# A change to a kernel

A Trainium2 kernel in raw Bass. Each change is traced through the code before it is run; then its result is given, and at the end why.

## The inputs

From the reference program:

~~~python
D_MODEL = 1024
BATCH = 1
SEQ = 128
DEPTH = 2
DEC_BATCH = 1
DEC_SEQ = 128
PAST_LEN = 128
GRID_W = 64
D_CONV = 512
N_HEADS = 8
HEAD_DIM = 64
V_DIM = 2 * HEAD_DIM
ATTN_W = N_HEADS * V_DIM
AXIS_DIM = HEAD_DIM // 2
ROPE_BASE = 10000.0
Q_BLOCK = 128
D_FF = 2816
N_EXPERTS = 8
TOP_K = 2
D_FF_EXPERT = 1408
N_DENSE = (DEPTH + 1) // 2
N_MOE = DEPTH // 2
ALPHA = (2 * DEPTH) ** 0.25
BETA = (8 * DEPTH) ** -0.25
LN_EPS = 1e-5
D_IN = 3 * D_CONV + 3 * ATTN_W + 2 * D_MODEL
IN_SPLITS = [D_CONV, 2 * D_CONV, 3 * D_CONV, 3 * D_CONV + ATTN_W, 3 * D_CONV + 2 * ATTN_W,
             3 * D_CONV + 3 * ATTN_W, 3 * D_CONV + 3 * ATTN_W + D_MODEL]
kernel_name = 'hybrid_diffusion_conv_diffattn_step'
_drawn_inputs = setup_inputs
def setup_inputs(seed: int = 0) -> dict:
    key = jax.random.key(seed)
    ks = iter(jax.random.split(key, 40))
    def nrm(shape, scale):
        return jax.random.normal(next(ks), shape, jnp.float32) * scale
    d = D_MODEL
    return {
        'x_prompt': nrm((BATCH, SEQ, d), 1.0),
        'x_sample': nrm((DEC_BATCH, DEC_SEQ, d), 1.0),
        'cache_k': nrm((DEC_BATCH, DEPTH, N_HEADS, PAST_LEN, V_DIM), 1.0),
        'cache_v': nrm((DEC_BATCH, DEPTH, N_HEADS, PAST_LEN, V_DIM), 1.0),
        'c': nrm((DEC_BATCH, d), 1.0),
        'c_ctx': nrm((d,), 1.0),
        'ln_in_g': 1.0 + nrm((d,), 0.02),
        'ln_in_b': nrm((d,), 0.02),
        'ada_w': nrm((DEPTH, d, 6 * d), 0.5 * d ** -0.5),
        'ada_b': nrm((DEPTH, 6 * d), 0.02),
        'w_in': nrm((DEPTH, d, D_IN), d ** -0.5),
        'conv_w': nrm((DEPTH, 3, D_CONV), 0.5),
        'conv_b': nrm((DEPTH, D_CONV), 0.02),
        'w_conv_out': nrm((DEPTH, D_CONV, d), D_CONV ** -0.5),
        'lam_q1': nrm((DEPTH, HEAD_DIM), 0.1),
        'lam_k1': nrm((DEPTH, HEAD_DIM), 0.1),
        'lam_q2': nrm((DEPTH, HEAD_DIM), 0.1),
        'lam_k2': nrm((DEPTH, HEAD_DIM), 0.1),
        'subln_g': 1.0 + nrm((DEPTH, V_DIM), 0.02),
        'w_attn_out': nrm((DEPTH, ATTN_W, d), ATTN_W ** -0.5),
        'w_out': nrm((DEPTH, d, d), BETA * d ** -0.5),
        'ln1_g': 1.0 + nrm((DEPTH, d), 0.02),
        'ln1_b': nrm((DEPTH, d), 0.02),
        'ln2_g': 1.0 + nrm((DEPTH, d), 0.02),
        'ln2_b': nrm((DEPTH, d), 0.02),
        'ffn_w_gate': nrm((N_DENSE, d, D_FF), d ** -0.5),
        'ffn_w_up': nrm((N_DENSE, d, D_FF), d ** -0.5),
        'ffn_w_down': nrm((N_DENSE, D_FF, d), BETA * D_FF ** -0.5),
        'moe_router': nrm((N_MOE, d, N_EXPERTS), d ** -0.5),
        'moe_w_gate': nrm((N_MOE, N_EXPERTS, d, D_FF_EXPERT), d ** -0.5),
        'moe_w_up': nrm((N_MOE, N_EXPERTS, d, D_FF_EXPERT), d ** -0.5),
        'moe_w_down': nrm((N_MOE, N_EXPERTS, D_FF_EXPERT, d), BETA * D_FF_EXPERT ** -0.5),
    }
def setup_inputs(seed=0):
    import zlib
    import numpy as np
    out = dict(_drawn_inputs(seed))
    spreads = {}
    factors = {'ln_in_b': 2.677,
     'conv_b': 31.312,
     'lam_q1': 7.013,
     'lam_k1': 8.0,
     'lam_q2': 6.765,
     'lam_k2': 8.0,
     'subln_g': 39.687,
     'ln_in_g': 2.774}
    for name, (base, spread) in spreads.items():
        noise = np.random.default_rng([zlib.crc32(name.encode()), seed]).standard_normal(out[name].shape)
        drawn = base * np.exp(spread * noise) if base else spread * noise
        out[name] = __import__('jax').numpy.asarray(drawn.astype(out[name].dtype))
    for name, factor in factors.items():
        out[name] = (out[name] * factor).astype(out[name].dtype)
    return out
~~~

## The kernel

This version passes the check below. Parts that the changes do not touch are left out, as marked.

~~~python
import math
from contextlib import ExitStack
import concourse.bass as bass
from concourse import mybir
F32 = mybir.dt.float32
F32R = mybir.dt.float32r
ALU = mybir.AluOpType
ACT = mybir.ActivationFunctionType
AX_X = mybir.AxisListType.X
P = 128
D = 1024
KD = D // P
T = 128
G = 2
DEPTH = 2
# ... lines 16 to 24 left out
COL = 512
D_IN = 6656
IN_BLOCKS = D_IN // COL
ADA_BLOCKS = 6 * D // COL
QUAD = 4
FIRST = 4
FIRST_POS = 3
GROUPS = [(i, i + 1) for i in range(FIRST)] + [(4 * i, 4 * i + 4) for i in range(1, 4)] + [(16, 18), (18, 20), (20, 22), (22, 24)]
LN_GROUP = {1: 7, 2: 8}
ROWS_AT = (0, 1, 0, 1, 0, 1, 1, 1, 1, 0, 1)
LATE = 22
# ... lines 36 to 41 left out
PARTS = 4
# ... lines 43 to 46 left out
JOBS = HEADS * G
IDLE = 8
PASSES = NE + 3
B_GB, B_GC, B_U, B_Q, B_K, B_V, B_GCONV, B_GATTN = 0, 1, 2, 3, 5, 7, 9, 11
# ... lines 51 to 54 left out
def program(nc, a, out):
    with ExitStack() as ctx:
# ... lines 57 to 72 left out
        ident = sb("ident", [P, P])
        ada_rows = sb("ada_rows", [P, 2, COL])
        ada_sums = sb("ada_sums", [P, 4, G * QUAD])
        cond = sb("cond", [P, G, KD])
        cond_st = sb("cond_st", [P, KD, 32 + G * (QUAD - 1)])
# ... lines 78 to 105 left out
        before = sb("before", [P, P])
# ... lines 107 to 117 left out
        bank = [ctx.enter_context(nc.psum_tensor(f"bank{i}", [P, COL], F32)) for i in range(8)]
# ... lines 119 to 121 left out
        flat = work[:, :, :].rearrange("p b n -> p (b n)")
        xhat_at = [flat[:, b * 1024:(b + 2) * 1024].rearrange("p (g d) -> p g d", g=G) for b in (B_GB, B_V, B_GCONV, B_V)]
        modulated = flat[:, B_Q * 1024:(B_Q + 2) * 1024].rearrange("p (g k t) -> p g k t", g=G, k=KD)
        gate_bc = [[flat[:, b * 1024:(b + 1) * 1024] for b in bs] for bs in ((B_K, B_K + 1), (B_U, B_GATTN + 1))]
        h = flat[:, B_GCONV * 1024:B_GCONV * 1024 + G * FF].rearrange("p (g f) -> p g f", g=G)
        tokens = flat[:, B_K * 1024:(B_K + 2) * 1024].rearrange("p (g d) -> p g d", g=G)
        raw_xT = tokens.rearrange("p g (k t) -> p g k t", t=T)
        slot_no = cache[:, 0, 0, :]
        last_terms = cache[:, 0, 3:3 + 2 * G, :].rearrange("p (i g) t -> p i g t", i=2)
        last_sel, last_selT = cache[:, 1, 0:G, :], cache[:, 1, G:2 * G, :]
        first_sel = cache[:, 0, 1:1 + G, :]
        x_slot, y_slot = tokens[:, 0, :], tokens[:, 1, :]
        best_y = [flat[:, b * 1024:(b + 2) * 1024].rearrange("p (g d) -> p g d", g=G) for b in (B_Q, B_V)]
        att = flat[:, B_GATTN * 1024:(B_GATTN + 2) * 1024]
        e_buf = att[:, 0:1024].rearrange("p (b s k) -> p b s k", b=2, s=2)
        p_buf = att[:, 1024:1536].rearrange("p (b k) -> p b k", b=2)
        pT_buf = att[:, 1536:2048].rearrange("p (b k) -> p b k", b=2)
        first_rows = flat[:, 12288:12288 + 3 * P]
        vec_rows, bias_rows, c_rows = (flat[:, 12288 + i * P:12288 + (i + 1) * P] for i in range(3))
        ln_gb = [flat[:, b * 1024:(b + 2) * 1024].rearrange("p (w d) -> p w d", w=2) for b in (B_GCONV, 0, 0, 0, 0)]
        rope_t = flat[:, B_U * 1024:(B_U + 1) * 1024]
        sq = lamv[:, 0:2, :].rearrange("p a d -> p (a d)")
        def blk(b, g):
            return work[:, b, g * COL:(g + 1) * COL]
        def four(b):
            return b[:, :].rearrange("p (k t) -> p k t", t=T)
        def conv_res(c):
            return work[:, B_U, c * G * T:(c + 1) * G * T].rearrange("p (g t) -> p g t", g=G)
# ... lines 150 to 158 stand in the diff
            return (bank[0], bank[1]) if pos % 2 == 0 else (bank[6], bank[7])
        def head_of(j):
            return 4 * (j // 8) + j % 4
        def lam_init(l):
            return 0.8 - 0.6 * math.exp(-0.3 * l)
        def head(b0, j):
            return work[:, b0 + j // 8, (j % 8) * VD:(j % 8 + 1) * VD]
        raw_in = [[sem(f"raw_in{i}_{u}") for u in range(2)] for i in range(SLOTS)]
        hi_done = sem("hi_done")
        lo_done = sem("lo_done")
        parts_free = sem("parts_free")
        in_out0 = sem("in_out0")
        in_out1 = sem("in_out1")
        ld_vec, ld_small, ld_lam = sem("ld_vec"), sem("ld_small"), sem("ld_lam")
        ld_x = [sem("ld_x0"), sem("ld_x1")]
        ld_first = sem("ld_first")
        early_in = [sem(f"early_in{i}") for i in range(3)]
        unit_in = [[sem(f"unit_in{i}{j}") for j in range(PARTS // 2)] for i in range(FIRST_POS)]
        rows_clear, turned_kept, first_coef, first_act, first_dve, first_hi, first_ok = (
            sem(n) for n in ("rows_clear", "turned_kept", "first_coef", "first_act", "first_dve", "first_hi", "first_ok"))
        ld_c, ld_cache, ld_ln = sem("ld_c"), sem("ld_cache"), sem("ld_ln")
        stored, kv_kept = sem("stored"), sem("kv_kept")
        ident_ok, const_ok = sem("ident_ok"), sem("const_ok")
        pool_s, dve_s, act_s = sem("pool_s"), sem("dve_s"), sem("act_s")
        c_t, silu_ok, cond_zero, ada_sum, ada_out = (
            sem(n) for n in ("c_t", "silu_ok", "cond_zero", "ada_sum", "ada_out"))
        vec_t, vec_ok = sem("vec_t"), sem("vec_ok")
# ... lines 186 to 188 left out
        xhat_t, mod_act, mod_dve, mod_hi, mod_ok = (sem(n) for n in ("xhat_t", "mod_act", "mod_dve", "mod_hi", "mod_ok"))
# ... lines 190 to 200 left out
        spare = [ada_rows[:, 0, :], ada_rows[:, 1, :], qkT[:, :, :].rearrange("p y n -> p (y n)")[:, 0:COL],
# ... lines 202 to 216 left out
        xt_t, xt_ok, mask_ok, pos_mm, plan_ok, rows_ok = (sem(n) for n in ("xt_t", "xt_ok", "mask_ok", "pos_mm", "plan_ok", "rows_ok"))
# ... lines 218 to 258 left out
        def quad_done(l, tick):
            ends = [h for h in halves_at(l, tick) if h + 1 == 2 * GROUPS[group_of(h // (2 * QUAD))][1]]
# ... lines 261 to 275 left out
        late_halves = range(2 * LATE, 2 * DEPTH * ADA_BLOCKS)
        EMPTY_AT = [Q_LAYER * SLOTS + 2 * i + 1 for i in range(len(early) + len(late_halves))]
# ... lines 278 to 312 left out
        FULL = (COL, 4)
# ... lines 314 to 325 left out
        def multiplied(eng, q, s, unit=PARTS - 1):
# ... lines 327 to 441 left out
        def _(pool):
# ... lines 443 to 449 left out
            then(pool.memset(ident[:, :], 0.0))
            then(pool.affine_select(out=ident[:, :], in_=ident[:, :], compare_op=ALU.not_equal, fill=1.0, base=0,
# ... lines 452 to 492 left out
            for l in range(DEPTH):
# ... lines 494 to 509 left out
                pool.dma_start(gate_rows[2 * l:2 * l + gates].rearrange("n g (k d) -> k n g d", d=P),
                               ada_rows[0:KD, 0, 0:gates * G * P].rearrange("k (n g d) -> k n g d", n=gates, d=P)).then_inc(gate_kept, 16)
# ... lines 512 to 528 left out
            def late_load(i):
                n, half = divmod(late_halves[i], 2)
                k = 4 // len(late_home[i])
                for at, tile in enumerate(late_home[i]):
                    r0 = (half * 4 + at * k) * P
# ... lines 534 to 540 left out
            for g in range(G):
                pool.wait_ge(xt_ok, 2 * G)
                for i in range(2):
                    pool.indirect_dma_start(x_rows, bass.IndirectOffsetOnAxis(ap=row_no[:, i, g:g + 1], axis=0),
                                            tokens[:, g, :], None).then_inc(x_sent, 16)
            pool.wait_ge(gate_row, DEPTH + 1)
            pool.dma_start(gate_rows[3].rearrange("g (k d) -> k g d", d=P),
                           ada_rows[0:KD, 0, G * P:2 * G * P].rearrange("k (g d) -> k g d", d=P)).then_inc(gate_kept, 16)
# ... lines 549 to 566 left out
        def _(act):
# ... lines 568 to 572 left out
            def hi(q, s, units=range(PARTS), kind=FULL):
                for unit in units:
                    at, n = cut(kind, unit)
                    r, half, turn = ring(q, s, unit // 2)
                    if unit % 2 == 0:
                        act.wait_ge(raw_in[r][half], turn * 16)
                    act.wait_ge(parts_free, q * (PARTS * SLOTS) + (PARTS * s + unit + 1))
                    at += half * 2 * UNIT
                    nc.scalar.activation(w_hi[:, unit, 0:n], raw[:, r, at:at + n], ACT.Copy).then_inc(hi_done, 1)
# ... lines 582 to 584 left out
            def ln_scale(n, g):
# ... lines 586 to 588 left out
                for half in range(2):
                    at = slice(half * COL, (half + 1) * COL)
                    nc.scalar.activation(xhat_at[n][:, g, at], x[:, g, at], ACT.Identity, bias=nmr[:, g:g + 1], scale=rstd[:, g:g + 1])\
                        .then_inc(xhat_ok, 1)
            def modulate(n, g, half=0):
                act.wait_ge(xhat_t, 2 * (G * n + g) + half + 1)
                for k in range(4 * half, 4 * half + 4):
                    ins = nc.scalar.activation(modulated[:, g, k, :], bank[4 * g + half][:, k % 4 * T:(k % 4 + 1) * T], ACT.Identity,
                                               bias=modB[:, n, k, g:g + 1], scale=modA[:, n, k, g:g + 1])
                ins.then_inc(mod_act, 1)
            def modulated_hi(n, g, half):
                act.wait_ge(mod_act, G * (n - 1) + g + 1)
                if half:
                    act.wait_ge(mod_dve, G * (n - 1) + g + 1)
                at = slice(4 * half, 4 * half + 4)
                nc.scalar.activation(xT_hi[:, at, g, :], modulated[:, g, at, :], ACT.Copy).then_inc(mod_hi, 1)
            def to_next(n, q):
                if n % 2:
                    nc.scalar.activation(sd[:, G:G + 1], eps_c[:, 0:1], ACT.Sqrt)
                hi(q, 0, (0,))
                ln_std(n, 0)
                ln_scale(n, 0)
                act.wait_ge(coef_ok, n)
                modulate(n, 0)
                for half in range(2):
                    modulated_hi(n, 0, half)
                hi(q, 0, (1, 2, 3))
                ln_std(n, 1)
                ada_copy(LN_GROUP[n])
                ln_scale(n, 1)
                modulate(n, 1)
                for half in range(2):
                    modulated_hi(n, 1, half)
            def raw_turned_kept(i):
                act.wait_ge(raw_t, i + 1)
                nc.scalar.activation(raw_xT[:, i // 2, i % 2 * 4:i % 2 * 4 + 4, :], four(bank[4 + i]), ACT.Copy).then_inc(raw_kept, 1)
# ... lines 625 to 631 stand in the diff
            def to_experts(n, q):
                nc.scalar.activation(sd[:, G:G + 1], eps_c[:, 0:1], ACT.Sqrt)
                hi(q, 0, (0,))
                ln_std(n, 0)
                ln_scale(n, 0)
                hi(q, 0, (1,))
                for i in range(2 * G):
                    raw_turned_kept(i)
                ln_std(n, 1)
                act.wait_ge(coef_ok, n)
                modulate(n, 0)
                ln_scale(n, 1)
                modulate(n, 1)
                token_half(0, 0)
# ... lines 646 to 654 stand in the diff
                nc.scalar.activation(rs[:, 2, :], rs[:, 2, :], ACT.Exp).then_inc(r_exp, 1)
                act.sem_inc(y_sent, 16)
            def ada_copy(i):
# ... lines 658 to 664 stand in the diff
                nc.scalar.activation(ada_rows[0:KD, 0, at], bank[0][0:KD, at], ACT.Copy).then_inc(gate_row, 1)
            def expert(q, ec, last):
                for j in range(PER_EXPERT):
                    nq, ns, n = q + (j + 1) // SLOTS, (j + 1) % SLOTS, (KINDS + [FULL])[j + 1]
                    ahead = j < PER_EXPERT - 1 or not last
                    if ahead:
                        hi(nq, ns, (0, 1), n)
                    if j in (2, 4, 6):
                        c = j // 2 - 1
                        k0, k1 = DOWN[c]
                        act.wait_ge(hT_t, ec * CHUNKS + (c + 1))
                        for g in range(G):
                            ins = nc.scalar.activation(hT_hi[:, k0:k1, g, :],
                                                       bank[2 + g][:, 0:(k1 - k0) * T].rearrange("p (k t) -> p k t", t=T),
                                                       ACT.Copy)
                        ins.then_inc(hT_hi_ok, 1)
                    if ahead:
                        hi(nq, ns, (2, 3), n)
                    if j in (0, 2, 4):
                        n = WIDE[j // 2]
                        multiplied(act, q + j // SLOTS, j % SLOTS)
                        for g in range(G):
                            ins = nc.scalar.activation(h[:, g, j // 2 * COL:j // 2 * COL + n], bank[g][:, 0:n], ACT.Silu)
                        ins.then_inc(g_silu, 1)
            def gathered(p):
                for i in range(2):
                    act.wait_ge(gx_t, p + 1)
                    nc.scalar.activation(xT_hi[:, 4 * i:4 * i + 4, 0, :], four(bank[i]), ACT.Copy).then_inc(gx_hi, 1)
            def one_pass(q, p, last, first=False):
                for j in range(PER_EXPERT):
                    nq, ns, n = q + (j + 1) // SLOTS, (j + 1) % SLOTS, (PASS_KINDS + [FULL])[j + 1]
                    ahead = j < PER_EXPERT - 1 or not last
                    if j in (5, 6, 7):
# ... lines 698 to 700 left out
                        nc.scalar.activation(hT_hi[:, k0:k1, 0, :], bank[4 + c % 2][:, 0:(k1 - k0) * T].rearrange("p (k t) -> p k t", t=T),
                                             ACT.Copy).then_inc(hT_hi_ok, 1)
                    if ahead:
                        hi(nq, ns, (0, 1), n)
                    if j == 4 and first:
                        act.wait_ge(gate_t, DEPTH + 1)
                        nc.scalar.activation(ada_rows[0:KD, 0, G * P:2 * G * P], bank[5][0:KD, 0:G * P], ACT.Copy).then_inc(gate_row, 1)
                    if j == 2 and last:
                        act.wait_ge(back_t, 1)
                        nc.scalar.activation(last_selT, bank[5][:, 0:G * P].rearrange("p (g t) -> p g t", g=G), ACT.Copy)\
# ... lines 711 to 713 left out
                    if j == 8:
# ... lines 715 to 719 left out
                        nc.scalar.activation(y_slot[:, 0:COL], bank[6][:, :], ACT.Copy).then_inc(y_ok, 1)
                    if ahead:
                        hi(nq, ns, (2, 3), n)
                    if j == 7 and last:
                        for g in range(G):
                            act.wait_ge(y_in[0][g], 16)
                            nc.scalar.activation(best_y[0][:, g, :], best_y[0][:, g, :], ACT.Copy, scale=rs[:, 3, g:g + 1])\
                                .then_inc(y_gated, 1)
                    if j == 8:
                        multiplied(act, q + j // SLOTS, j % SLOTS)
                        nc.scalar.activation(y_slot[:, COL:2 * COL], bank[7][:, :], ACT.Copy).then_inc(y_ok, 1)
# ... lines 731 to 751 left out
            at = G * (QUAD - 1)
            nc.scalar.activation(cond_st[:, :, at:at + G], cond[:, :, :].rearrange("p g k -> p k g"), ACT.Copy).then_inc(silu_ok, 1)
            def first_unit_hi(n):
# ... lines 755 to 762 left out
                nc.scalar.activation(w_hi[:, n % PARTS, :], raw[:, r, c0:c0 + UNIT], ACT.Copy).then_inc(hi_done, 1)
            def first_modulated(i):
# ... lines 765 to 767 left out
                for k in range(2 * i, 2 * i + 2):
                    ins = nc.scalar.activation(modulated[:, 0, k, :], modulated[:, 0, k, :], ACT.Identity,
                                               bias=modB[:, 0, k, 0:1], scale=modA[:, 0, k, 0:1])
                ins.then_inc(first_act, 1)
                for g, done in enumerate((first_act, first_dve)):
                    act.wait_ge(done, i + 1)
                    nc.scalar.activation(xT_hi[:, ks, g, :], modulated[:, g, ks, :], ACT.Copy).then_inc(first_hi, 1)
# ... lines 775 to 781 left out
            for l in range(DEPTH):
                q0 = turn0[l]
                def evacuated(pos, as_is=False):
# ... lines 785 to 789 left out
                    if b < B_GCONV:
                        if b == B_GB:
                            act.wait_ge(x_ok, 2 * l + 1)
                        nc.scalar.activation(blk(b, 0), banks[0][:, :], ACT.Copy).then_inc(in_out0, 1)
                    elif as_is:
                        for g, kept in enumerate((in_out0, in_out1)):
                            nc.scalar.activation(blk(b, g), banks[g][:, :], ACT.Copy).then_inc(kept, 1)
# ... lines 797 to 799 left out
                def conv_part(c):
                    act.wait_ge(conv_f, KC * l + c + 1)
                    nc.scalar.activation(hT_hi[:, c, :, :], conv_res(c), ACT.Copy).then_inc(conv_hi, 1)
                def qk_kept(j):
# ... lines 804 to 807 left out
                    nc.scalar.activation(qkT[:, j % 2, 0:n], bank[QK][:, 0:n], ACT.Copy).then_inc(j_qkT, 1)
# ... lines 809 to 823 left out
                def heads_std(half):
                    act.wait_ge(j_sq, JOBS * l + JOBS // 2 * (half + 1))
                    at = slice(JOBS // 2 * half, JOBS // 2 * (half + 1))
                    nc.scalar.activation(osd[:, at], osq[:, at], ACT.Sqrt, bias=eps_c[:, 0:1], scale=1.0 / VD).then_inc(osd_ok, 1)
                def heads_turned(some):
                    for i in some:
                        act.wait_ge(oT_t, 4 * l + i + 1)
                        k0 = 4 - 4 * (i // 2)
                        nc.scalar.activation(hT_hi[:, k0:k0 + 4, i % 2, :], four(bank[i % 2]), ACT.Copy,
                                             scale=sublng[:, l:l + 1]).then_inc(oT_hi, 1)
                def merged_turned(l, some):
                    for i in some:
                        act.wait_ge(m_t, 4 * l + i + 1)
                        nc.scalar.activation(xT_hi[:, 4 * (i // 2):4 * (i // 2) + 4, i % 2, :], four(bank[i % 2]), ACT.Copy)\
                            .then_inc(m_hi, 1)
                for tick in ticks(l):
# ... lines 840 to 844 left out
                    hi(*slot(l, pos + 1), (unit,))
# ... lines 846 to 866 left out
                hi(q0, 2, (0, 1))
                heads_turned((0, 1))
                hi(q0, 2, (2, 3))
                heads_turned((2, 3))
                hi(q0 + 1, 0)
                gates_in_rows(l)
                hi(q0 + 1, 1, (0, 1, 2))
                merged_turned(l, (0, 1))
                hi(q0 + 1, 1, (3,))
                hi(q0 + 1, 2, (0, 1))
# ... lines 877 to 879 left out
                else:
                    act.wait_ge(slot_mm, 1)
                    nc.scalar.activation(slot_no, bank[2][:, P:2 * P], ACT.Copy)
                    nc.scalar.activation(r_sums[:, :, :, :].rearrange("p w g e -> p (w g e)"), bank[2][:, 0:2 * G * NE], ACT.Copy)\
                        .then_inc(slot_ok, 1)
                hi(q0 + 1, 2, (2, 3))
# ... lines 886 to 892 left out
                else:
# ... lines 894 to 904 left out
                    nc.scalar.activation(before[:, :], ident[:, :], ACT.Copy, scale=rstd[:, 0:1]).then_inc(diag_ok, 1)
                    for half in range(2):
                        act.wait_ge(fin_mm, half + 1)
                        nc.scalar.activation(x[:, 0, half * COL:(half + 1) * COL], bank[4 + half][:, :], ACT.Copy).then_inc(fin_ok, 1)
        @block.vector
        def _(dve):
# ... lines 911 to 916 left out
            def lo(q, s, units=range(PARTS), kind=FULL):
                for unit in units:
                    at, n = cut(kind, unit)
                    r, half, _ = ring(q, s, unit // 2)
                    dve.wait_ge(hi_done, q * (PARTS * SLOTS) + (PARTS * s + unit + 1))
                    at += half * 2 * UNIT
                    V.tensor_tensor(w_lo[:, unit, 0:n], raw[:, r, at:at + n], w_hi[:, unit, 0:n].bitcast(F32),
# ... lines 924 to 934 left out
            def modulate(n, g):
                dve.wait_ge(xhat_t, 2 * (G * n + g + 1))
                for k in range(4, KD):
                    ins = V.tensor_scalar(modulated[:, g, k, :], bank[4 * g + 1][:, (k - 4) * T:(k - 3) * T],
                                          modA[:, n, k, g:g + 1], modB[:, n, k, g:g + 1], ALU.mult, ALU.add)
                ins.then_inc(mod_dve, 1)
            def modulated_rests(n, g, half):
                dve.wait_ge(mod_hi, 2 * (G * (n - 1) + g) + half + 1)
                at = slice(4 * half, 4 * half + 4)
                V.tensor_tensor(xT_lo[:, at, g, :], modulated[:, g, at, :], xT_hi[:, at, g, :].bitcast(F32), ALU.subtract)\
                    .then_inc(mod_ok, 1)
            def residual_norm(n, q):
# ... lines 947 to 951 left out
                def added(g, half):
                    at = slice(half * COL, (half + 1) * COL)
                    then(V.scalar_tensor_tensor(out=x[:, g, at], in0=x[:, g, at], scalar=ALPHA, in1=gate_bc[n % 2][g][:, at],
# ... lines 955 to 1096 left out
            def late_kept():
                i = len(GROUPS) - 1
# ... lines 1099 to 1139 left out
            def expert_residual_norm(n):
# ... lines 1141 to 1147 left out
                for g in range(G):
                    for half in range(2):
                        dve.wait_ge(back_mm, 2 * g + half + 1)
                        at = slice(half * COL, (half + 1) * COL)
                        ins = V.tensor_tensor(gate_bc[n % 2][g][:, at], bank[2 * g + half][:, :], gate_bc[n % 2][g][:, at], ALU.mult)
# ... lines 1153 to 1157 left out
                for g in range(G):
# ... lines 1159 to 1167 left out
                    for half in range(2):
                        at = slice(half * COL, (half + 1) * COL)
                        V.scalar_tensor_tensor(out=x[:, g, at], in0=x[:, g, at], scalar=rstd[:, g:g + 1], in1=ln_gb[2 * DEPTH][:, 1, at],
# ... lines 1171 to 1189 left out
            V.memset(cond_st[:, :, :], 0.0).then_inc(cond_zero, 1)
# ... lines 1191 to 1193 left out
            def ada_keep(i, cols):
                ada_summed(i, cols)
                b0, b1 = GROUPS[i]
# ... lines 1197 to 1201 left out
            def ada_summed(i, cols):
                v0, n = GROUPS[i][0] % QUAD, GROUPS[i][1] - GROUPS[i][0]
# ... lines 1204 to 1226 left out
            def first_modulated(i):
                for k in range(2 * i, 2 * i + 2):
                    ins = V.tensor_scalar(modulated[:, 1, k, :], modulated[:, 1, k, :], modA[:, 0, k, 1:2], modB[:, 0, k, 1:2],
                                          ALU.mult, ALU.add)
                ins.then_inc(first_dve, 1)
            def first_rests(i):
                ks = slice(2 * i, 2 * i + 2)
                for g in range(G):
                    dve.wait_ge(first_hi, G * i + g + 1)
                    V.tensor_tensor(xT_lo[:, ks, g, :], modulated[:, g, ks, :], xT_hi[:, ks, g, :].bitcast(F32), ALU.subtract)\
# ... lines 1237 to 1247 left out
            for half in range(2):
                at = slice(half * COL, (half + 1) * COL)
                V.tensor_scalar(xhat_at[0][:, 1, at], x[:, 1, at], rstd[:, 1:2], nmr[:, 1:2], ALU.mult, ALU.add).then_inc(xhat_ok, 1)
            dve.wait_ge(vec_t, 1)
            then(V.tensor_copy(biasT[:, :], bank[6][:, P:2 * P]))
            for g in range(G):
                for half in range(2):
                    dve.wait_ge(xhat_t, 2 * g + half + 1)
                    V.tensor_copy(modulated[:, g, 4 * half:4 * half + 4, :], four(bank[4 * g + half])).then_inc(turned_kept, 1)
# ... lines 1257 to 1293 left out
            for l in range(DEPTH):
# ... lines 1295 to 1304 left out
                def conv(c):
# ... lines 1306 to 1308 left out
                    t = bank[ADA][:, :].rearrange("p (w g t) -> p w g t", w=2, g=G)
# ... lines 1310 to 1325 left out
                def heads_scaled(half):
                    at = slice(JOBS // 2 * half, JOBS // 2 * (half + 1))
                    dve.wait_ge(osd_ok, 2 * l + half + 1)
                    then(V.reciprocal(ors[:, at], osd[:, at]))
                    o = work[:, B_Q + half, :].rearrange("p (j d) -> p j d", j=8)
                    V.tensor_tensor(o, o, ors[:, at].unsqueeze(2).to_broadcast([P, 8, VD]), ALU.mult).then_inc(on_ok, 1)
                def heads_rests(some):
                    for i in some:
                        dve.wait_ge(oT_hi, 4 * l + i + 1)
                        k0 = 4 - 4 * (i // 2)
                        at = (slice(None), slice(k0, k0 + 4), i % 2, slice(None))
                        V.scalar_tensor_tensor(out=hT_lo[at], in0=four(bank[i % 2]), scalar=sublng[:, l:l + 1],
                                               in1=hT_hi[at].bitcast(F32), op0=ALU.mult, op1=ALU.subtract).then_inc(oT_ok, 1)
# ... lines 1339 to 1436 left out
                def merged_rests(some):
                    for i in some:
                        dve.wait_ge(m_hi, 4 * l + i + 1)
                        at = (slice(None), slice(4 * (i // 2), 4 * (i // 2) + 4), i % 2, slice(None))
                        V.tensor_tensor(xT_lo[at], four(bank[i % 2]), xT_hi[at].bitcast(F32), ALU.subtract).then_inc(m_ok, 1)
# ... lines 1442 to 1477 left out
        def _(pe):
            def mm3(o, hi, lo, wh, wl, start, stop):
                pe.matmul(o, hi, wh, start=start, stop=False)
                pe.matmul(o, lo, wh, start=False, stop=False)
                return pe.matmul(o, hi, wl, start=False, stop=stop)
# ... lines 1483 to 1486 left out
            def idle_products(n, b=2):
                for i in range(n):
                    ins = pe.matmul(bank[b][:, :], idle[:, 0:P], idle[:, :], start=i == 0, stop=i == n - 1)
                return ins
            def first_block(q, outs, n, norm):
                if norm:
                    for n_half in range(2 * GROUPS[LN_GROUP[norm]][0], 2 * GROUPS[LN_GROUP[norm]][1] - 1):
                        ada_half(n_half)
                for g, o in enumerate(outs):
                    for unit in range(PARTS):
                        if unit % 2 == 0:
                            pe.wait_ge(mod_ok, 2 * (G * (norm - 1) + g) + unit // 2 + 1)
                        if norm and g == 0 and unit == 1:
                            ada_half(2 * GROUPS[LN_GROUP[norm]][1] - 1)
# ... lines 1501 to 1559 left out
            def transpose_xhat(n, g, ks=range(KD)):
                for k in ks:
                    if k % 4 == 0:
                        pe.wait_ge(xhat_ok, 2 * (G * n + g) + k // 4 + 1)
                    ins = pe.transpose(bank[4 * g + k // 4][:, (k % 4) * T:(k % 4 + 1) * T],
                                       xhat_at[n][:, g, k * P:(k + 1) * P], ident[:, :])
                    if k % 4 == 3:
                        ins.then_inc(xhat_t, 1)
            def gates_turned(l):
                pe.wait_ge(ada_kept, (FIRST + 2, FIRST + 6)[l])
                for i in range(2 - l):
                    for g in range(G):
                        ins = pe.matmul(bank[0][0:KD, (G * i + g) * P:(G * i + g + 1) * P], adaT[:, l, 2 + 3 * i, :, g], ident[:, :],
                                        start=True, stop=True)
                ins.then_inc(gate_t, 1)
            def expert(q, ec, start, last, norm):
                def transpose_h(c):
                    k0, k1 = DOWN[c]
                    pe.wait_ge(h_ok, ec * CHUNKS + (c + 1))
                    for g in range(G):
                        for k in range(k0, k1):
                            ins = pe.transpose(bank[2 + g][:, (k - k0) * T:(k - k0 + 1) * T], h[:, g, k * P:(k + 1) * P],
                                               ident[:, :])
# ... lines 1583 to 1614 left out
            def gather(p):
                pe.wait_ge(x_in, p * 16)
                for k in range(KD):
                    ins = pe.transpose(bank[k // 4][:, (k % 4) * T:(k % 4 + 1) * T], x_slot[:, k * P:(k + 1) * P], ident[:, :])
                ins.then_inc(gx_t, 1)
            def one_pass(q, p, first, last, rest=None):
                hc = (p + DENSE_PARTS) * CHUNKS
                def transpose_h(c):
                    k0, k1 = DOWN[c]
                    pe.wait_ge(h_ok, hc + (c + 1))
                    for k in range(k0, k1):
                        ins = pe.transpose(bank[4 + c % 2][:, (k - k0) * T:(k - k0 + 1) * T], h[:, 0, k * P:(k + 1) * P], ident[:, :])
                    ins.then_inc(hT_t, 1)
                for j in range(2 * CHUNKS):
# ... lines 1629 to 1640 left out
                    if j == 0 and first:
                        ada_turn(len(GROUPS) - 1, bank[4][:, :])
                    if j == 3 and first:
                        pe.wait_ge(ada_kept, len(GROUPS))
                        for g in range(G):
                            ins = pe.matmul(bank[5][0:KD, g * P:(g + 1) * P], adaT[:, 1, 5, :, g], ident[:, :], start=True, stop=True)
# ... lines 1647 to 1649 left out
                    if j == 1 and last:
                        pe.wait_ge(back_sel, 1)
                        pe.wait_ge(hT_ok, hc)
                        for g in range(G):
                            ins = pe.transpose(bank[5][:, g * P:(g + 1) * P], last_sel[:, g, :], ident[:, :])
# ... lines 1655 to 1662 left out
                    if d == 0 and not first:
                        pe.wait_ge(y_ok, p * 2)
                    row_units(q + j // SLOTS, j % SLOTS, bank[6:8], hT_hi, hT_lo, k0, k1, d == 0, d == CHUNKS - 1)
                    if d == 0:
                        transpose_h(CHUNKS - 1)
                        if not last:
                            pe.wait_ge(g_silu, hc + CHUNKS)
                            gather(p + 1)
            ACC = [bank[4:6], bank[6:8]]
            pe.sem_inc(parts_free, PARTS)
            pe.wait_ge(ident_ok, 1)
            pe.wait_ge(ld_c, 32)
            pe.transpose(bank[7][:, 0:P], c_rows, ident[:, :]).then_inc(c_t, 1)
            def ada_half(h):
                b, half = h // 2, h % 2
                v = b % QUAD
                if b < LATE:
                    r, seat_half, turn = seat(place["ada", b, half])
                    tiles = [raw[:, r, (4 * seat_half + j) * COL:(4 * seat_half + j + 1) * COL] for j in range(4)]
                    landed, count = raw_in[r][seat_half], turn * 16
                else:
                    i_late = h - 2 * LATE
                    tiles = [late_part(i_late, j) for j in range(4)]
                    landed, count = late_in[i_late], 16 * len(late_home[i_late])
                i = [b0 <= b < b1 for b0, b1 in GROUPS].index(True)
                if b == GROUPS[i][0] and half == 0 and b:
                    pe.wait_ge(ada_out, i)
# ... lines 1690 to 1696 stand in the diff
                pe.wait_ge(ada_out, i + 1)
                for c in range(4):
                    ins = pe.transpose(cols[:, c * P:(c + 1) * P], ada_rows[:, ROWS_AT[i], c * P:(c + 1) * P], ident[:, :])
                ins.then_inc(ada_cols, 1)
            def first_multiplied(n):
                pos, unit = first_unit(n)
                unit_ready(0, 0, n)
                for g, o in enumerate(in_banks(0, pos)):
                    if pos == 0:
                        pe.wait_ge(first_ok, G * unit + g + 1)
                    for k in range(2):
                        kk = 2 * unit + k
                        ins = mm3(o[:, :], xT_hi[:, kk, g, :], xT_lo[:, kk, g, :], part(w_hi, n % PARTS, k, COL),
                                  part(w_lo, n % PARTS, k, COL), kk == 0, kk == KD - 1)
                ins.then_inc(parts_free, 1)
            def first_halves(i):
                at, w = G * (QUAD - 1 - i), COL // 2
                for half in range(2):
                    tile, landed, count = first_home(i, half)
                    if i and half == 0:
                        pe.wait_ge(ada_out, i)
                    pe.wait_ge(landed, count)
                    for k in range(KD):
                        j = k % 4
                        ins = pe.matmul(bank[ADA][32 * j:32 * j + 32, half * w:(half + 1) * w], cond_st[:, k, at:at + 32],
                                        tile[:, k * w:(k + 1) * w], start=k < 4, stop=k >= 4)
                    ins.then_inc(ada_sum, 1)
            first_cols = bank[2][:, :]
            pe.wait_ge(ld_first, 48)
            pe.transpose(bank[6][:, P:2 * P], bias_rows, ident[:, :]).then_inc(vec_t, 1)
# ... lines 1727 to 1732 left out
            idle_products(16, 7)
            for n in range(FIRST_UNITS):
                pos, unit = first_unit(n)
                first_multiplied(n)
                if n == FIRST_POS:
                    pe.wait_ge(ld_vec, 16 * N_VEC)
                    pe.transpose(bank[2][:, P:2 * P], vec_rows, ident[:, :]).then_inc(vec_t, 1)
# ... lines 1740 to 1746 left out
            for l in range(DEPTH):
# ... lines 1748 to 1750 left out
                def conv_transposes(c):
                    if c == 0:
                        pe.wait_ge(gcu_ok, l + 1)
                        pe.wait_ge(ada_out, group_of(quads(l)[-1]) + 1)
                    else:
                        pe.wait_ge(conv_f, KC * l + c)
                    for i, b in enumerate((B_GB, B_GC)):
                        for g in range(G):
                            ins = pe.transpose(bank[ADA][:, (2 * i + g) * T:(2 * i + g + 1) * T],
                                               work[:, b, g * COL + c * P:g * COL + (c + 1) * P], ident[:, :])
                    ins.then_inc(conv_t, 1)
                def qk_turned(j):
# ... lines 1763 to 1773 left out
                    pe.transpose(o[:, 0:T], head(B_Q, j), ident[:, :])
                    ins = pe.transpose(o[:, T:2 * T], head(B_K, j), ident[:, :])
                    if keys(j) > T:
                        ins = pe.transpose(o[:, 2 * T:3 * T], cache[:, 0, head_of(j), :], ident[:, :])
# ... lines 1778 to 1785 left out
                def p_turned(j):
# ... lines 1787 to 1789 left out
                    for k in range(keys(j) // T):
                        ins = pe.transpose(bank[PO][:, k * T:(k + 1) * T], p_buf[:, j % 2, k * T:(k + 1) * T], ident[:, :])
# ... lines 1792 to 1802 left out
                for pos in range(FIRST_POS if l == 0 else 0, IN_BLOCKS):
# ... lines 1804 to 1811 left out
                    for unit in range(PARTS):
# ... lines 1813 to 1831 left out
                        for n_half in halves_at(l, tick):
                            ada_half(n_half)
# ... lines 1834 to 1836 left out
                def out_pair(i):
                    for h in out_halves(i) if l == 0 else ():
                        ada_half(h)
                def turn_heads(some):
                    for i in some:
                        pe.wait_ge(on_ok, 2 * l + i // 2 + 1)
                        for k in range(4):
                            ins = pe.transpose(bank[i % 2][:, k * T:(k + 1) * T], head(B_Q, 4 * i + k), ident[:, :])
                        ins.then_inc(oT_t, 1)
                def turn_merged(some):
                    for i in some:
# ... lines 1848 to 1850 left out
                        for k in range(4):
                            ins = pe.transpose(bank[i % 2][:, k * T:(k + 1) * T],
                                               work[:, B_GCONV + i // 2, (i % 2) * COL + k * P:(i % 2) * COL + (k + 1) * P], ident[:, :])
# ... lines 1854 to 1882 left out
                if l:
                    pe.wait_ge(r_coef_ok, 1)
                    for k in range(KD):
                        pe.matmul(bank[2][:, 0:2 * G * NE], all_ones[:, :], r_coef[:, k, :, :, :].rearrange("p w g e -> p (w g e)"),
                                  start=k == 0, stop=k == KD - 1)
                    pe.matmul(bank[2][:, P:2 * P], all_ones[:, :], before[:, :], start=True, stop=False)
                    pe.matmul(bank[2][:, P:2 * P], all_ones[:, :], ident[:, :], start=False, stop=True).then_inc(slot_mm, 1)
                pe.wait_ge(m_ok, 4 * l + 4)
                if l == 0:
                    ada_turn(group_of(OUT_QUAD), bank[2][:, :])
                rows_by_group(q0 + 1, 2, xT_hi, xT_lo, 4, 8)
                q0 += 2
                if l == 0:
                    transpose_xhat(1, 0)
                    for e in range(DENSE_PARTS):
                        expert(q0 + e * Q_EXPERT, e, e == 0, e == DENSE_PARTS - 1, None if e else 1)
                else:
                    def raw_turned(g, half):
                        pe.wait_ge(x_half, 2 * g + half + 1)
                        for k in range(4):
                            ins = pe.transpose(bank[4 + 2 * g + half][:, k * T:(k + 1) * T],
                                               x[:, g, (4 * half + k) * P:(4 * half + k + 1) * P], ident[:, :])
                        ins.then_inc(raw_t, 1)
                    def routed(g, half):
                        pe.wait_ge(raw_kept, 2 * g + half + 1)
                        for k in range(4 * half, 4 * half + 4):
                            ins = pe.matmul(bank[2][:, g * NE:(g + 1) * NE], raw_xT[:, g, k, :], r_coef[:, k, 0, g, :],
                                            start=k == 0, stop=k == KD - 1)
# ... lines 1911 to 1917 stand in the diff
                            for g in range(G):
                                ins = pe.matmul(bank[half][:, (k % 4) * T:(k % 4 + 1) * T], tokens[:, g, k * P:(k + 1) * P],
# ... lines 1920 to 1925 stand in the diff
                        if unit == 2:
                            pe.wait_ge(xt_ok, 2 * G)
                            selected(1).then_inc(gx_t, 1)
                    raw_turned(0, 0)
                    raw_turned(0, 1)
                    raw_turned(1, 0)
                    transpose_xhat(3, 0, range(0, 4))
                    idle_products(2, 2)
                    raw_turned(1, 1)
                    routed(0, 0)
                    routed(0, 1)
# ... lines 1937 to 1947 stand in the diff
                            ins = pe.matmul(bank[2][:, 64 + i * NE:64 + (i + 1) * NE], m[:, :], one_hot[:, g, :],
                                            start=t == 0, stop=t == len(terms) - 1)
# ... lines 1950 to 1966 stand in the diff
                    with pe.Fori(1, last_pass) as p:
                        one_pass(p * Q_EXPERT + q0, p, False, False)
                    one_pass(last_pass * Q_EXPERT + q0, last_pass, False, True)
                    for g in range(G):
                        pe.wait_ge(rows_summed, g + 1)
                        for half in range(2):
                            o = bank[2 * g + half][:, :]
                            pe.matmul(o, ident[:, :], best_y[0][:, g, half * COL:(half + 1) * COL], start=True, stop=False)
                            if g == 0:
                                pe.wait_ge(y_ok, last_pass * 2 + (half + 1))
                            pe.matmul(o, last_selT[:, g, :], y_slot[:, half * COL:(half + 1) * COL], start=False, stop=True)\
                                .then_inc(back_mm, 1)
                    pe.wait_ge(ld_ln, 32 * (2 * DEPTH + 1))
                    for half in range(2):
                        pe.matmul(bank[4 + half][:, :], all_ones[0:1, :], ln_gb[2 * DEPTH][0:1, 1, half * COL:(half + 1) * COL],
                                  start=True, stop=False)
                    idle_products(16, 6)
                    pe.wait_ge(diag_ok, 1)
                    pe.wait_ge(scaled_ok, 1)
                    for half in range(2):
                        pe.matmul(bank[4 + half][:, :], before[:, :], x[:, 0, half * COL:(half + 1) * COL], start=False, stop=True)\
                            .then_inc(fin_mm, 1)
_INS = ["x_prompt", "x_sample", "cache_k", "cache_v", "c", "c_ctx", "ln_in_g", "ln_in_b", "ada_w", "ada_b", "w_in",
        "conv_w", "conv_b", "w_conv_out", "lam_q1", "lam_k1", "lam_q2", "lam_k2", "subln_g", "w_attn_out", "w_out",
        "ln1_g", "ln1_b", "ln2_g", "ln2_b", "ffn_w_gate", "ffn_w_up", "ffn_w_down", "moe_router", "moe_w_gate",
        "moe_w_up", "moe_w_down"]
_OUTS = [(1, T, D), (1, T, D), (1, DEPTH, HEADS, T, VD), (1, DEPTH, HEADS, T, VD)]
# ... lines 1994 to 2015 left out
~~~

## The check

Each version is built for the chip and then run in the instruction-level simulator with its race detector on. The run must end, and the outputs must be finite and agree with the reference within bounds. A version can fail by a data race, a semaphore race, a deadlock, NaN or inf, wrong values, a read of memory that it has not written, or a refusal by the build. The simulator fills memory that was never written with NaN and refuses most reads of bytes that still belong to an earlier tile.

## Change 1, to the kernel above

~~~diff
--- before.py
+++ after.py
@@ -150,9 +150,13 @@
         def keys(j):
             return 2 * T if j % 8 >= 4 else T
         QK, ADA, PO = 2, 3, 5
+        TOKEN_BANKS = ((6, 4), (4, 5))
+        LATE_BANK = 7
         SCORES = (4, QK)
         def scores(i):
             return bank[SCORES[i]]
+        def ada_bank(i):
+            return LATE_BANK if i == len(GROUPS) - 1 else ADA
         def in_banks(l, pos):
             if l == 0 and pos == FIRST_POS - 1:
                 return bank[4], bank[5]
@@ -625,7 +629,7 @@
             def token_half(g, half):
                 order = 2 * half + g
                 act.wait_ge(xt_t, order + 1)
-                nc.scalar.activation(tokens[:, g, half * COL:(half + 1) * COL], bank[(6, 4)[g] + half][:, :], ACT.Copy).then_inc(xt_ok, 1)
+                nc.scalar.activation(tokens[:, g, half * COL:(half + 1) * COL], bank[TOKEN_BANKS[half][g]][:, :], ACT.Copy).then_inc(xt_ok, 1)
             def first_gathered(half):
                 act.wait_ge((sel_half, gx_t)[half], 1)
                 nc.scalar.activation(xT_hi[:, 4 * half:4 * half + 4, 0, :], four(bank[half]), ACT.Copy).then_inc(gx_hi, 1)
@@ -646,9 +650,9 @@
                 token_half(1, 0)
                 modulate(n, 0, 1)
                 first_gathered(0)
+                hi(q, 0, (2, 3))
+                token_half(0, 1)
                 ada_copy(len(GROUPS) - 1)
-                token_half(0, 1)
-                hi(q, 0, (2, 3))
                 token_half(1, 1)
                 first_gathered(1)
                 act.wait_ge(r_max, 1)
@@ -658,7 +662,7 @@
                 act.wait_ge(ada_sum, 2 * GROUPS[i][1])
                 if i >= 2:
                     act.wait_ge(ada_kept, i if ROWS_AT[i] == ROWS_AT[i - 1] else i - 1)
-                nc.scalar.activation(ada_rows[:, ROWS_AT[i], :], bank[ADA][:, :], ACT.Copy).then_inc(ada_out, 1)
+                nc.scalar.activation(ada_rows[:, ROWS_AT[i], :], bank[ada_bank(i)][:, :], ACT.Copy).then_inc(ada_out, 1)
             def gates_in_rows(l):
                 act.wait_ge(gate_t, l + 1)
                 at = slice(0, (2 - l) * G * P)
@@ -1690,7 +1694,7 @@
                 pe.wait_ge(landed, count)
                 at = G * (QUAD - 1 - v)
                 for j in range(4):
-                    ins = pe.matmul(bank[ADA][32 * j:32 * j + 32, :], cond_st[:, 4 * half + j, at:at + 32], tiles[j],
+                    ins = pe.matmul(bank[LATE_BANK if b >= LATE else ADA][32 * j:32 * j + 32, :], cond_st[:, 4 * half + j, at:at + 32], tiles[j],
                                     start=b == GROUPS[i][0] and half == 0, stop=b == GROUPS[i][1] - 1 and half == 1)
                 ins.then_inc(ada_sum, 1)
             def ada_turn(i, cols):
@@ -1911,7 +1915,7 @@
                         return ins
                     def tokens_turned(g, half):
                         for k in range(4):
-                            ins = pe.transpose(bank[(6, 4)[g] + half][:, k * T:(k + 1) * T], modulated[:, g, 4 * half + k, :], ident[:, :])
+                            ins = pe.transpose(bank[TOKEN_BANKS[half][g]][:, k * T:(k + 1) * T], modulated[:, g, 4 * half + k, :], ident[:, :])
                         ins.then_inc(xt_t, 1)
                     def selected(half):
                         for k in range(4 * half, 4 * half + 4):
@@ -1920,6 +1924,10 @@
                                                 first_sel[:, g, :], start=g == 0, stop=g == G - 1)
                         return ins
                     def second_half(unit):
+                        if unit == 0:
+                            ada_half(late_halves[3])
+                            pe.wait_ge(mod_act, G * 2 + 3)
+                            tokens_turned(0, 1)
                         if unit == 1:
                             pe.wait_ge(mod_dve, G * 2 + 1)
                             tokens_turned(1, 1)
@@ -1937,11 +1945,11 @@
                     routed(1, 0)
                     routed(1, 1).then_inc(r_col, 1)
                     transpose_xhat(3, 0, range(4, 8))
-                    ada_half(late_halves[0])
+                    idle_products(5, 0)
                     transpose_xhat(3, 1)
                     pe.wait_ge(mod_act, G * 2 + 1)
                     tokens_turned(0, 0)
-                    ada_half(late_halves[1])
+                    ada_half(late_halves[0])
                     pe.wait_ge(mask_ok, 1)
                     for i, terms in enumerate((((before, 0),), ((all_ones, 0), (before, 1)))):
                         for t, (m, g) in enumerate(terms):
@@ -1950,17 +1958,15 @@
                     ins.then_inc(pos_mm, 1)
                     pe.wait_ge(mod_act, G * 2 + 2)
                     tokens_turned(1, 0)
-                    ada_half(late_halves[2])
+                    idle_products(3, 0)
                     pe.wait_ge(xt_ok, 2)
                     pe.wait_ge(sel_ok, 1)
                     selected(0).then_inc(sel_half, 1)
                     for g in range(G):
                         ins = pe.matmul(bank[6][:, 0:NE], all_ones[:, :], one_hot[:, g, :], start=g == 0, stop=g == G - 1)
                     ins.then_inc(pos_mm, 1)
-                    ada_half(late_halves[3])
-                    pe.wait_ge(mod_act, G * 2 + 3)
-                    tokens_turned(0, 1)
-                    pe.wait_ge(ada_out, len(GROUPS))
+                    for n_half in late_halves[1:3]:
+                        ada_half(n_half)
                     one_pass(q0, 0, True, False, second_half)
                     pe.wait_ge(plan_ok, 1)
                     last_pass = pe.value_load(plan[0:1, 0:1], min_val=NE - 1, max_val=PASSES - 1)
~~~

### Trace

1. Hunks in order.
   - H1 adds `TOKEN_BANKS = ((6, 4), (4, 5))`, `LATE_BANK = 7`, and `ada_bank(i)`, which is 7 for the last group and 3 otherwise.
   - H2: `token_half` on ACT reads `bank[TOKEN_BANKS[half][g]]`.
   - H3: in `to_experts`, `hi(q, 0, (2, 3))` and `token_half(0, 1)` now precede the last `ada_copy`.
   - H4: `ada_copy` reads `bank[ada_bank(i)]`.
   - H5: `ada_half` writes bank 7 for `b >= LATE`.
   - H6: `tokens_turned` on PE uses `TOKEN_BANKS`.
   - H7: `second_half(0)` gains the fourth late half and `tokens_turned(0, 1)`.
   - H8: the first late half after `transpose_xhat(3, 0, range(4, 8))` becomes `idle_products(5, 0)`; late half 1 becomes late half 0.
   - H9: late half 2 becomes `idle_products(3, 0)`; late halves 1 and 2 go just before `one_pass`; the waits `mod_act` 7 and `ada_out` `len(GROUPS)` leave that place.

2. Token banks. The old expression `(6, 4)[g] + half` gave (g0,h0)=6, (g1,h0)=4, (g0,h1)=7, (g1,h1)=5. The new table gives 6, 4, 4, 5. Only (g0,h1) moves, from bank 7 to bank 4, and writer and reader use the same table.

3. Can `tokens_turned(0, 1)` overwrite bank 4 before ACT has copied (g1,h0)? PE has already passed `pe.wait_ge(xt_ok, 2)` before `selected(0)`. ACT's `token_half(0, 0)` and `token_half(1, 0)` each add one to `xt_ok`, and they are the first two to do so. Count 2 therefore means the bank 4 copy is complete. Closed by that wait.

4. Bank 4 is next written by `ada_turn(len(GROUPS) - 1, bank[4][:, :])` in `one_pass` at `j == 0`. It opens with `pe.wait_ge(ada_out, i + 1)`, with i = 10, so the count is 11. ACT makes increment 11 in the last `ada_copy`, which H3 places after `token_half(0, 1)`. The Trainium skill's PSUM page says that ScalarE's queue is strict FIFO, so the copy from bank 4 comes earlier on that engine. With H3's reorder this wait covers that copy. The exact position of the `rest` call is in lines left out, but the late copy cannot occur before all four halves have raised `ada_sum`.

5. Bank 7 for the late group. `GROUPS` has 4+3+4 = 11 entries and the last is (22, 24); `LATE` is 22, so `late_halves` is 44 to 47 and `ada_bank(10)` matches the writer's test. The start flag falls on half 44 and the stop flag on half 47, in order: `late_halves[0]`, `[1:3]`, then `[3]`. `ada_copy(10)` waits `ada_sum` 2*24 = 48.

6. Is bank 7 free when half 44 starts? `raw_turned(1, 1)` writes `bank[4 + 2 * g + half]` = bank 7. ACT copies it in `raw_turned_kept(3)` and raises `raw_kept` to 4. PE's `routed(1, 1)` waits `raw_kept` 4 before half 44. Closed. The later y products in `bank[6:8]` follow `ada_turn`'s wait on `ada_out` 11, so the late copy out of bank 7 is done by then.

7. Deadlock from H3? ACT waits in `token_half(0, 1)` for `xt_t` 3, which PE raises in `second_half(0)` after `mod_act` 7. That count comes from `modulate(n, 0, 1)`, earlier in ACT's list than `token_half(0, 1)`. The visible waits form no cycle; the surrounding `row_units` call is left out.

8. Now `idle_products(5, 0)`. Its body is `pe.matmul(bank[b][:, :], idle[:, 0:P], idle[:, :], start=i == 0, ...)`, so all 512 columns of bank 0 are overwritten five times. What does bank 0 hold then? `transpose_xhat(3, 0, range(0, 4))` was issued a few lines above. It writes `bank[4 * g + k // 4]` with g = 0 and k = 0..3, which is bank 0, columns 0 to 511. Its increment at k = 3 makes `xhat_t` 13.

9. Who reads those bytes? In `to_experts` with n = 3, ACT runs `modulate(n, 0)`: `act.wait_ge(xhat_t, 2 * (G * n + g) + half + 1)` is 13, and it then reads `bank[4 * g + half][:, k % 4 * T:...]`, bank 0, for k = 0..3. Completion raises `mod_act` to 5, since G*2+1 = 5 is what PE later waits for before `tokens_turned(0, 0)`.

10. Does anything hold PE's idle products until that read is done? The PE waits before them, in order, are:
    - `x_half` in the `raw_turned` calls;
    - `xhat_ok` 13 for `range(0, 4)`;
    - `raw_kept` 1 to 4 in the `routed` calls;
    - `xhat_ok` 14 for `range(4, 8)`.

    `xhat_ok` 14 comes from ACT's `ln_scale(n, 0)`. `raw_kept` 4 comes from the loop `for i in range(2 * G): raw_turned_kept(i)`. Both stand before `ln_std(n, 1)`, `act.wait_ge(coef_ok, n)` and `modulate(n, 0)` in ACT's list. So every visible wait is met by something older than the read. `pe.wait_ge(mod_act, G * 2 + 1)`, the wait that covers it, stands two lines after the idle products, behind `transpose_xhat(3, 1)`.

11. Could ACT's read be ordered the other way, after the idle products? Its wait `xhat_t` 13 is satisfied by transposes issued before them, and `coef_ok` is not raised by a visible PE instruction at this place. Even if it were ordered after, the data read would be the product of `idle` with itself instead of xhat. Neither order is enforced, so a PE write and an ACT read of the same bank 0 columns are unordered. The skill's PSUM page adds that a TensorE write and a ScalarE read of one bank and quadrant at the same time raise a collision rather than being arbitrated.

12. The replaced line, `ada_half(late_halves[0])`, wrote bank 3 at this point, so the former kernel did not touch bank 0 there. The other filler, `idle_products(2, 2)`, uses bank 2, which `routed(0, 0)` restarts with `start=k == 0`.

13. `idle_products(3, 0)` comes after `pe.wait_ge(mod_act, G * 2 + 2)`. `mod_act` 6 covers `modulate(n, 0)` as well, since it is earlier on ACT. Bank 0 is dead by then and `selected(0)` restarts it with `start=g == 0`. That one is harmless; only the five-product filler is misplaced.

14. Weighing. The bank moves to 4 and 7 and the ACT reorder close by `xt_ok`, `raw_kept` and `ada_out`. The early filler overwrites bank 0 between the transposes of group 0's first half and ACT's read of them, with no wait between. Wrong values would follow whenever the filler lands first, and ACT must still do `ln_std(n, 1)` and wait `coef_ok` before reading. The missing ordering exists on every schedule, and the race detector is on, so the forecast is a data race on bank 0, ahead of wrong values.

Verdict before the run: it fails with a data race (chance of passing: 4 in 100).

### Result

The version failed with a data race.

~~~text
PsumBankConflict: PSUM bank conflict (core 0): PE WRITE(bank0) and the earlier Activation READ(bank0) both use PSUM bank 0, partitions 0-31, and nothing orders them: the earlier instruction is Activation instruction #529 and engine PE is only synchronized with Activation instructions through #524.
Prior Instruction I-2164 : ACT Activation out=[dt.float32@work_set+3456:[[13312, 128], [1, 128]]] in=[dt.float32@bank0_set+384:[[512, 128], [1, 128]], dt.float32@modB_set+54:[[64, 128], [1, 1]], dt.float32@modA_set+54:[[64, 128], [1, 1]], 0] func=ActivationFunctionType.Identity  update:S[mod_act]++1
Current Instruction I-9019 :  PE Matmult out=[dt.float32@bank0_set:[[512, 128], [1, 512]]] in=[dt.float32r@idle_set:[[512, 128], [1, 512]], dt.float32r@idle_set:[[512, 128], [1, 128]]] start_tensor_calc=True stop_tensor_calc=False tile_size=(128, 128) tile_position=(0, 0) 
~~~

## Trying a fix

Steps 8 to 10 found this fault. The prior ACT read at `bank0_set+384`, with `modB_set+54`, is `modulate(3, 0)` for k = 3; the PE write is the first product of `idle_products(5, 0)`. A repair needs a bank whose last reader is already waited for.

~~~diff
--- before.py
+++ after.py
@@ -1946,5 +1946,5 @@
                     routed(1, 1).then_inc(r_col, 1)
                     transpose_xhat(3, 0, range(4, 8))
-                    idle_products(5, 0)
+                    idle_products(5, 7)
                     transpose_xhat(3, 1)
                     pe.wait_ge(mod_act, G * 2 + 1)
~~~

Bank 7 last held `raw_turned(1, 1)`; `routed(1, 1)` waits for `raw_kept` 4, its copy. The fillers are never read, and half 44 restarts all four quadrants with `start`. `transpose_xhat(3, 1)` and `tokens_turned(0, 0)` use banks 4 to 6, and no count changes. `idle_products(3, 0)` already follows `mod_act` 6. The remaining risk is a hidden fault around `second_half(0)` and `ada_turn`, whose surrounding `row_units` lines are left out, or in reuse of the late tiles. Chance of passing: 85 in 100.

The patched version passed the check.

The run confirms that the change passes with the five fillers in bank 7; it was not run on a chip. The patch cures the fault and gives up none of the change. Bank 0 would meet the same condition if the fillers stood behind the `mod_act` 5 wait; that placement was not run. `idle_products(3, 0)` needs no mending. The doubts over left-out lines did not show.

## Why change 1 failed

The rule, from the message and the Trainium skill's PSUM page, is that accesses by two engines to one bank and quadrant must be ordered. Before the change this place held `ada_half(late_halves[0])`, which wrote bank 3, and the next printed PE write to bank 0, in `selected(0)`, stood behind the `mod_act` waits. A run on a chip could go wrong: the page says that such a write and read at the same time collide, and the filler could also overwrite unread data.

The trace in hindsight. Steps 8 to 10 decided it: the filler's bank 0, the `modulate` read and the missing `mod_act` wait. The recounts hold: `xhat_t` 13, `mod_act` 5, 11 groups, late halves 44 to 47.

Step 10 is false in one detail: "The PE waits before them, in order" puts every `x_half` wait before `xhat_ok` 13, but `raw_turned(1, 1)` waits for `x_half` 4 after it. The conclusion is unaffected. Step 8's "overwritten five times" is also false: only the first product has `start=i == 0` true, and the other four accumulate onto it. The first alone destroys the old contents, so the forecast stands.

The doubts about banks 4 and 7 and about deadlock (steps 3 to 7) are settled for the simulator by the patched version, which keeps those moves. Steps 4 and 7 leaned on left-out lines around the `rest` and `row_units` calls.

To carry over. When a write to a PSUM bank is added, even a filler that nothing reads, check that every other engine's access to the same bank and quadrant is ordered before or after it, and that it overwrites nothing still to be read.
